# A change to a kernel

A Trainium2 kernel in raw Bass. Each change is traced through the code before it is run; then its result is given, and at the end why.

## The inputs

From the reference program:

~~~python
D_MODEL = 2048
BATCH = 1
SEQ = 256
DEPTH = 1
PLE_DIM = 256
EPS = 1e-6
CONV_CH = D_MODEL // 4
CONV_WIDTH = 31
GLA_HEADS = 4
GLA_DV = D_MODEL // 16
GLA_DK = GLA_DV // 2
GLA_GATE_RANK = 16
GLA_TAU = 16.0
GLA_CHUNK = 64
MOBA_HEADS = 8
MOBA_HD = D_MODEL // 16
MOBA_BLOCK = 256
MOBA_TOPK = 3
MOBA_Q_CHUNK = 64
N_BRANCH = 3
FFN_DIM = ((8 * D_MODEL // 3 + 255) // 256) * 256
FFN_CONV_WIDTH = 3
IN_SIZES = (2 * CONV_CH,
            GLA_HEADS * GLA_DK,
            GLA_HEADS * GLA_DK,
            GLA_HEADS * GLA_DV,
            GLA_HEADS * GLA_DV,
            GLA_GATE_RANK,
            MOBA_HEADS * MOBA_HD,
            MOBA_HEADS * MOBA_HD,
            MOBA_HEADS * MOBA_HD)
IN_COLS = sum(IN_SIZES)
kernel_name = "hybrid_conformer_gla_moba_block"
_drawn_inputs = setup_inputs
def setup_inputs(seed: int = 0) -> dict:
    key = jax.random.key(seed)
    ks = jax.random.split(key, 32)
    L, D, F = DEPTH, D_MODEL, FFN_DIM
    def w(k, shape, fan_in):
        return jax.random.normal(k, shape, jnp.float32) * (fan_in ** -0.5)
    def gain(k, shape):
        return 1.0 + 0.05 * jax.random.normal(k, shape, jnp.float32)
    def bias(k, shape):
        return 0.01 * jax.random.normal(k, shape, jnp.float32)
    return {
        "x": jax.random.normal(ks[0], (BATCH, SEQ, D), jnp.float32),
        "p": jax.random.normal(ks[1], (DEPTH, BATCH, SEQ, PLE_DIM), jnp.float32),
        "norm_mix_g": gain(ks[2], (L, D)),
        "w_in": w(ks[3], (L, D, IN_COLS), D),
        "conv_w": w(ks[4], (L, CONV_WIDTH, CONV_CH), CONV_WIDTH),
        "conv_b": bias(ks[5], (L, CONV_CH)),
        "conv_ln_g": gain(ks[6], (L, CONV_CH)),
        "conv_ln_b": bias(ks[7], (L, CONV_CH)),
        "w_conv_out": w(ks[8], (L, CONV_CH, D), CONV_CH),
        "gla_w_a2": w(ks[9], (L, GLA_GATE_RANK, GLA_HEADS * GLA_DK), GLA_GATE_RANK),
        "gla_b_a": bias(ks[10], (L, GLA_HEADS * GLA_DK)),
        "gla_norm_g": gain(ks[11], (L, GLA_DV)),
        "w_gla_out": w(ks[12], (L, GLA_HEADS * GLA_DV, D), GLA_HEADS * GLA_DV),
        "moba_q_norm_g": gain(ks[13], (L, MOBA_HD)),
        "moba_k_norm_g": gain(ks[14], (L, MOBA_HD)),
        "w_moba_out": w(ks[15], (L, MOBA_HEADS * MOBA_HD, D), MOBA_HEADS * MOBA_HD),
        "w_gate": w(ks[16], (L, D, N_BRANCH * D), D),
        "b_gate": bias(ks[17], (L, N_BRANCH * D)),
        "w_out": w(ks[18], (L, D, D), D),
        "norm_ffn_g": gain(ks[19], (L, D)),
        "w_up": w(ks[20], (L, D, 2 * F), D),
        "ffn_conv_w": w(ks[21], (L, FFN_CONV_WIDTH, 2 * F), FFN_CONV_WIDTH),
        "w_down": w(ks[22], (L, F, D), F),
        "norm_ple_g": gain(ks[23], (L, D)),
        "w_ple_gate": w(ks[24], (L, D, D), D),
        "w_ple": w(ks[25], (L, PLE_DIM, D), PLE_DIM),
    }
def setup_inputs(seed=0):
    import zlib
    import numpy as np
    out = dict(_drawn_inputs(seed))
    spreads = {}
    factors = {'conv_b': 8.0,
     'conv_ln_g': 3.001,
     'conv_ln_b': 27.555,
     'gla_b_a': 22.222,
     'gla_norm_g': 3.374,
     'moba_q_norm_g': 8.0,
     'moba_k_norm_g': 8.0,
     'b_gate': 8.0,
     'norm_ple_g': 26.56}
    for name, (base, spread) in spreads.items():
        noise = np.random.default_rng([zlib.crc32(name.encode()), seed]).standard_normal(out[name].shape)
        drawn = base * np.exp(spread * noise) if base else spread * noise
        out[name] = __import__('jax').numpy.asarray(drawn.astype(out[name].dtype))
    for name, factor in factors.items():
        out[name] = (out[name] * factor).astype(out[name].dtype)
    return out
~~~

## The kernel

This version passes the check below. Parts that the changes do not touch are left out, as marked.

~~~python
import numpy as np
import concourse.bass as bass
from concourse import mybir
F32 = mybir.dt.float32
F32R = mybir.dt.float32r
ALU = mybir.AluOpType
ACT = mybir.ActivationFunctionType
AX_X = mybir.AxisListType.X
P = 128
D = 2048
S = 256
TT = S // P
# ... lines 13 to 22 left out
RING = 4
W = 512
CH = 1024
QD = 4
C_VAL, C_GATE, C_QK, C_GV, C_GR, C_GA, C_MQ, C_MK, C_MV = 0, 512, 1024, 1536, 2048, 2560, 2576, 3600, 4624
GROUPS = []
def _plan():
    c = 0
    for name, count, chunks in (("val", 1, 8), ("gate", 1, 8), ("qk", 1, 8), ("alow", 1, 2),
                                ("gv", 1, 8), ("gr", 1, 8), ("mq", 1, 8), ("mk", 1, 8),
                                ("mq2", 1, 8), ("mk2", 1, 8), ("mv", 2, 8), ("yA", 4, 2),
                                ("gA", 4, 8), ("yB", 4, 2), ("gB", 4, 8), ("yC", 4, 4),
# ... lines 35 to 39 left out
UP1 = _plan()
PAIRS1, PAIRS2 = 6, 5
K1, K2 = PAIRS1 * QD, PAIRS2 * QD
DOWN1 = UP1 + 16 * PAIRS1
UP2 = DOWN1 + 4 * K1 // 2
DOWN2 = UP2 + 16 * PAIRS2
# ... lines 46 to 53 left out
FIRST = {(name, g): c0 for name, g, c0, _ in GROUPS}
# ... lines 55 to 57 left out
DECAY_CHUNKS = range(FIRST["alow", 0], LAST["alow", 0] + 1)
# ... lines 59 to 64 left out
MOBA = FIRST["yB", 0] - 4
# ... lines 66 to 71 left out
U_F = U_X1 + 4
U_X2 = U_F + PAIRS1 + PAIRS2
# ... lines 74 to 77 left out
class Down:
    def __init__(self, c0, steps, sevens, eights, unit0, stationaries, before):
        self.c0, self.steps, self.sevens = c0, steps, sevens
        self.size = 2 * steps
        self.unit0 = unit0
        self.made = stationaries
        self.g0 = before.g0 + 2 if before else 0
        self.t0 = before.t0 + sum(len(s) for s in before.sevens) if before else 0
# ... lines 86 to 101 left out
    def number(self, g, s):
        return self.t0 + sum(len(v) for v in self.sevens[:g]) + self.sevens[g].index(s)
    def through(self, g):
        return self.t0 + sum(len(v) for v in self.sevens[:g + 1])
FIRST_DOWN = Down(DOWN1, K1 // 2, ((4, 6, 8, 10), (3, 5, 7, 9)), ((0, 2, 4, 6, 8, 9, 10, 11),) * 2, U_F, 3, None)
SECOND_DOWN = Down(DOWN2, K2 // 2, ((4, 6, 8), (5, 7)), ((0, 2, 4, 6, 7, 8, 9), (0, 2, 4, 5, 6, 7, 8, 9)), U_F + PAIRS1, 4, FIRST_DOWN)
FORM_BLOCKS = 12
SEVEN_STEPS = SECOND_DOWN.through(1)
def trunk(nc, x, p, norm_mix_g, w_in, conv_w, conv_b, conv_ln_g, conv_ln_b, w_conv_out,
          gla_w_a2, gla_b_a, gla_norm_g, w_gla_out, moba_q_norm_g, moba_k_norm_g, w_moba_out,
          w_gate, b_gate, w_out, norm_ffn_g, w_up, ffn_conv_w, w_down,
# ... lines 113 to 123 left out
    raw = new("raw", [P, RING, CH])
    w_hi = new("w_hi", [P, RING, CH], F32R)
    w_lo = new("w_lo", [P, RING, CH], F32R)
# ... lines 127 to 200 left out
    t_sum = ar("t_sum", [P, 3, W], 0)
# ... lines 202 to 216 left out
    def sem(name):
        return nc.alloc_semaphore(name)
    chunk_landed = [sem(f"chunk_landed{i}") for i in range(RING)]
    chunk_high, chunk_split, chunk_used = sem("chunk_high"), sem("chunk_split"), sem("chunk_used")
    taken = [sem("taken0"), sem("taken1")]
    unit_full, unit_high, unit_split = sem("unit_full"), sem("unit_high"), sem("unit_split")
# ... lines 223 to 230 left out
        sem(n) for n in ("gain_turned", "gain_ready", "par_turned", "par_ready"))
    ssq_ready = sem("ssq_ready")
    xq_turned = sem("xq_turned")
    rx_ready = sem("rx_ready")
    glu_ready, glu_turned, glu_taken = sem("glu_ready"), sem("glu_turned"), sem("glu_taken")
    gqk_turned, gqk_ready = sem("gqk_turned"), sem("gqk_ready")
    gr_ready = sem("gr_ready")
    rs_spread, decay_bias_landed = sem("rs_spread"), sem("decay_bias_landed")
    act_step, dve_step, pool_step = sem("act_step"), sem("dve_step"), sem("pool_step")
    alow_copied = sem("alow_copied")
    la_sums, la_abs, la_exp, la_ready = sem("la_sums"), sem("la_abs"), sem("la_exp"), sem("la_ready")
    bc_sums, bc_ready = sem("bc_sums"), sem("bc_ready")
    conv_ready, mean_sums, xc_ready, xcsq_ready, var_sums, yh_ready, ytanh_ready = (
        sem(n) for n in ("conv_ready", "mean_sums", "xc_ready", "xcsq_ready", "var_sums", "yh_ready", "ytanh_ready"))
    xcsq_folded = sem("xcsq_folded")
    norm_sums, k_scaled, qk_turned, qk_taken = (sem(n) for n in ("norm_sums", "k_scaled", "qk_turned", "qk_taken"))
    exps_wanted, exps_ready, level_ready, level_sums, att_ready = (
        sem(n) for n in ("exps_wanted", "exps_ready", "level_ready", "level_sums", "att_ready"))
    gla_o, gla_osq, gla_r, gla_squares, gla_turned = (
        sem(n) for n in ("gla_o", "gla_osq", "gla_r", "gla_squares", "gla_turned"))
    sc_sums, sc_ready, sc_exp, pr_ready, pr_turned, pT_ready, pv_sums = (
        sem(n) for n in ("sc_sums", "sc_ready", "sc_exp", "pr_ready", "pr_turned", "pT_ready", "pv_sums"))
    gate_ready, gate_merged = sem("gate_ready"), sem("gate_merged")
    bias_landed = [sem("bias_landed0"), sem("bias_landed1")]
    m_turned = sem("m_turned")
    p_turned = sem("p_turned")
    x_turned = sem("x_turned")
    tap_ready, cg_ready, tg_ready = sem("tap_ready"), sem("cg_ready"), sem("tg_ready")
    r2_ready, pg_ready, out_ready = sem("r2_ready"), sem("pg_ready"), sem("out_ready")
# ... lines 260 to 270 stand in the diff
        return u + 1 - U_A
    def unit_dst(u):
        if u == U_A:
            return a_hi[:], a_lo[:], 4
        if u == U_B:
            return o_hi[:], o_lo[:], 4
        if u < U_P:
            return c_hi[:, u - U_C:u - U_C + 1, :], c_lo[:, u - U_C:u - U_C + 1, :], 1
        if u == U_P:
            return p_hi[:], p_lo[:], 2
        if u < U_X1:
            k = 4 * (u - U_M)
            return m_hi[:, k:k + 4, :], m_lo[:, k:k + 4, :], 4
        raise AssertionError(u)
    def decay_chunk(c):
        j = c - FIRST["alow", 0]
        return wa_both[:, 8 * j:8 * j + 8, :, :], raw[:, c % RING, :].rearrange("p (k n) -> p k n", k=8)[:, :, 0:GLA_RANK]
    def tokens(a):
        return a[:].rearrange("p (t j) s -> p t (j s)", t=TT)
    def turned(g):
        return (fa if g % 2 == 0 else fb)[:].rearrange("p b (j s) -> p (b j) s", j=2)
    def input_slot(k):
        e = k // 2
        return turned(e)[:, 2 * (k % 2) + (e // 2) % 2, :]
    def wait_taken(eng, n):
        eng.wait_ge(taken[n % 2], n // 2 + 1)
    NG_UP1 = N_STRAIGHT
    NG_DOWN1 = NG_UP1 + 2 * PAIRS1
    NG_UP2 = NG_DOWN1 + 4
    NG_DOWN2 = NG_UP2 + 2 * PAIRS2
# ... lines 301 to 308 left out
    X_HALF = 3 * (SECOND_DOWN.g0 + 2) + 1
    def ple_turned(g):
        return acc[0] if g == 1 else turned(g)
    def seven_steps():
        for st, kt0 in ((FIRST_DOWN, 0), (SECOND_DOWN, K1)):
            for g in range(2):
                for s in st.sevens[g]:
                    c = st.c0 + g * st.size + 2 * s
                    row, col = (kt0 + 2 * st.pair_of[g, s]) * P, 2 * g * W
                    yield st.number(g, s), c, row, col
# ... lines 319 to 321 left out
    def _(sp):
        def chunk(c, src, k, i=None, step=0):
            if i is not None:
                sp.wait_ge(chunk_split, i * step + (c - RING + 1))
            elif c >= RING:
                sp.wait_ge(chunk_split, c - RING + 1)
            sp.dma_start(raw[:, c % RING, :].rearrange("p (k n) -> p k n", k=k),
                         src.rearrange("(k p) n -> p k n", p=P)).then_inc(chunk_landed[c % RING], 16)
# ... lines 330 to 332 left out
        for name, g, c0, n in GROUPS:
            if name == "gate":
                sp.dma_start(bias[:, 0, 0:S], gla_b_a[0].unsqueeze(0).broadcast_to([P, S])).then_inc(decay_bias_landed, 16)
            if name == "gB" and g == 1:
                sp.wait_ge(chunk_used, FIRST["gB", 0])
                sp.dma_start(ptok[:], p[0, 0].rearrange("(t p) n -> p t n", p=P)).then_inc(p_landed, 16)
            if name in ("gA", "gB", "gC"):
                k = 4 * "ABC".index(name[1]) + g
                if k >= 2:
                    wait_taken(sp, NUMBER["g" + "ABC"[(k - 2) // 4], (k - 2) % 4])
                sp.dma_start(bias[:, k % 2, :], b_gate[0, k * W:(k + 1) * W].unsqueeze(0).broadcast_to([P, W])).then_inc(bias_landed[k % 2], 16)
            for j in range(n):
                c = c0 + j
                if c == 0:
                    first = raw[:, 0, :].rearrange("p (k n) -> p k n", k=2)
                    for k in range(2):
                        rows_k = slice(k * P, (k + 1) * P)
                        sp.dma_start(xtok[:, :, rows_k], x[0, :, rows_k].rearrange("(t p) n -> p t n", p=P)).then_inc((first_x, x_landed[0])[k], 16)
                        sp.dma_start(first[:, k, :], wi[rows_k, C_VAL:C_VAL + W]).then_inc((first_landed, chunk_landed[0])[k], 16)
                    continue
                if c < START:
                    k = slice(2 * c * P, 2 * c * P + 2 * P)
                    sp.dma_start(xtok[:, :, k], x[0, :, k].rearrange("(t p) n -> p t n", p=P)).then_inc(x_landed[c], 16)
                if name in cols:
                    chunk(c, wi[j * 256:(j + 1) * 256, cols[name]:cols[name] + W], 2)
                elif name == "alow":
                    chunk(c, wi[j * 1024:(j + 1) * 1024, C_GA:C_GA + P], 8)
                elif name == "mv":
                    chunk(c, wi[j * 256:(j + 1) * 256, C_MV + g * W:C_MV + (g + 1) * W], 2)
                elif name in ("gA", "gB", "gC"):
                    col = "ABC".index(name[1]) * D + g * W
                    chunk(c, wg[j * 256:(j + 1) * 256, col:col + W], 2)
                else:
                    w = {"yA": w_conv_out, "yB": w_gla_out, "yC": w_moba_out, "wout": w_out, "ple": w_ple}[name][0]
                    chunk(c, w[j * 256:(j + 1) * 256, g * W:(g + 1) * W], 2)
        def up(c0, pairs, pair0):
            with sp.Fori(0, pairs) as i:
                for part in range(2):
                    for j in range(8):
# ... lines 372 to 377 stand in the diff
                c, row, col = st.c0 + k, (kt0 + 2 * st.pair_of[g, s]) * P, (2 * g + side) * W
                if side and st.is_seven(k):
# ... lines 380 to 391 stand in the diff
        down(FIRST_DOWN, 0)
        up(UP2, PAIRS2, PAIRS1)
        down(SECOND_DOWN, K1)
        for g in range(4):
            for j in range(8):
                chunk(GATE_AT[g] + j, w_ple_gate[0][j * 256:(j + 1) * 256, g * W:(g + 1) * W], 2)
            if g >= 2:
                chunk(GATE_AT[g] + 8, w_ple[0][:, g * W:(g + 1) * W], 2)
        for g in range(4):
            for t in range(TT):
                if t == 0 or g == 3:
                    sp.wait_ge(out_ready, g + t + 1)
                sp.dma_start(out[0, t * P:(t + 1) * P, g * W:(g + 1) * W], fin[:, g, t, :]).then_inc(out_landed[g % 2], 16)
        for s in range(2):
            sp.wait_ge(out_landed[s], 16 * 2 * TT)
    @block.gpsimd
    def _(pool):
        nc.gpsimd.memset(ones[:], 1.0).then_inc(pool_step, 1)
        nc.gpsimd.memset(small[:, 15:16], -0.5).then_inc(pool_step, 1)
        pool.wait_ge(pool_step, 2)
        nc.gpsimd.affine_select(out=ident[:], in_=ones[:], compare_op=ALU.is_equal, fill=0.0, base=0,
                                pattern=[[-1, P]], channel_multiplier=1).then_inc(consts, 1)
        def rsqrt(n, cols, at=0):
            pool.wait_ge(ms_ready, n)
            nc.gpsimd.tensor_tensor(ms[:, at:at + cols], ms[:, at:at + cols], small[:, 15:16].to_broadcast([P, cols]),
                                    ALU.pow).then_inc(rs_ready, 1)
        n = 2
# ... lines 419 to 425 left out
        pool.wait_ge(chunk_used, 2)
# ... lines 427 to 434 left out
        n += 1
        pool.wait_ge(pool_step, n)
        blocks = tri[:].rearrange("p (b n) -> p b n", n=GLA_CHUNK)
        nc.gpsimd.affine_select(out=blocks, in_=blocks, compare_op=ALU.is_ge, fill=0.0, base=0,
                                pattern=[[-GLA_CHUNK, P // GLA_CHUNK], [0, GLA_CHUNK]],
                                channel_multiplier=1).then_inc(pool_step, 1)
        n += 1
        pool.wait_ge(pool_step, n)
        nc.gpsimd.affine_select(out=tri[:], in_=tri[:], compare_op=ALU.is_ge, fill=0.0, base=0,
                                pattern=[[1, P]], channel_multiplier=-1).then_inc(pool_step, 1)
        n += 1
        nc.gpsimd.memset(masks[:], 1.0).then_inc(pool_step, 1)
        n += 1
        for i in range(7):
            half = 1 << i
            v = masks[:, i, :].rearrange("p (b l) -> p b l", l=half)
            pool.wait_ge(pool_step, n)
            nc.gpsimd.affine_select(out=v, in_=v, compare_op=ALU.is_ge, fill=0.0, base=0,
                                    pattern=[[-2 * half, P // (2 * half)], [0, half]],
                                    channel_multiplier=1).then_inc(pool_step, 1)
            n += 1
            pool.wait_ge(pool_step, n)
            nc.gpsimd.affine_select(out=v, in_=v, compare_op=ALU.is_ge, fill=0.0, base=half - 1,
                                    pattern=[[2 * half, P // (2 * half)], [0, half]],
                                    channel_multiplier=-1).then_inc(pool_step if i < 6 else consts, 1)
            n += 1
# ... lines 461 to 478 stand in the diff
            nc.tensor.matmul(dst, stat_hi, mov_hi, start=first, stop=False, skip_group_check=True)
            nc.tensor.matmul(dst, stat_hi, mov_lo, start=False, stop=False, skip_group_check=True)
            return nc.tensor.matmul(dst, stat_lo, mov_hi, start=False, stop=last, skip_group_check=True)
        def wide_chunk(c, part, kt, first, last, low_first, i, step):
            pe.wait_ge(chunk_split, i * step + (c + 1))
            tiles = [(k, j, slice(k * W + j * P, k * W + (j + 1) * P)) for k in range(2) for j in range(QD)]
            def joined():
                for k, j, w in tiles:
                    mm = nc.tensor.matmul(wide[part][:, j, :], w_hi[:, c % RING, w], h_both[:, kt + k, :, :].rearrange("p h s -> p (h s)"),
                                          start=first and k == 0, stop=last and low_first and k == 1, skip_group_check=True)
                return mm
            def low():
                for k, j, w in tiles:
                    mm = nc.tensor.matmul(wide[part][:, j, S:2 * S], w_lo[:, c % RING, w], h_hi[:, kt + k, :],
                                          start=False, stop=last and not low_first and k == 1, skip_group_check=True)
                return mm
            if low_first:
                low()
                mm = joined()
            else:
                joined()
                mm = low()
            mm.then_inc(chunk_used, 1)
        def token_chunk(c, s, a_h, a_l, kt, first, last, i=None, step=0):
            pe.wait_ge(chunk_split, c + 1 if i is None else i * step + (c + 1))
            dst = flat(acc[s])
            for t in range(TT):
                for k in range(2):
# ... lines 507 to 509 left out
                    nc.tensor.matmul(o, sh, w_hi[:, c % RING, w], start=first and k == 0, stop=False, skip_group_check=True)
                    nc.tensor.matmul(o, sh, w_lo[:, c % RING, w], start=False, stop=False, skip_group_check=True)
                    mm = nc.tensor.matmul(o, sl, w_hi[:, c % RING, w], start=False, stop=last and k == 1, skip_group_check=True)
                if c in (END - 2, END - 1) and t < TT - 1:
                    mm.then_inc(tile0_sums, 1)
            mm.then_inc(chunk_used, 1)
# ... lines 516 to 568 left out
        def opening_chunk(c):
            dst = flat(acc[0])
            o = [dst[:, t * W:(t + 1) * W] for t in range(TT)]
            for k in range(2):
# ... lines 573 to 579 left out
                for t in range(TT):
                    nc.tensor.matmul(o[t], h_hi[:, kt, t * P:(t + 1) * P], w_hi[:, c % RING, w], start=kt == 0, stop=False, skip_group_check=True)
                pe.wait_ge(input_low, kt + 1)
                for t in range(TT):
                    nc.tensor.matmul(o[t], h_lo[:, kt, t * P:(t + 1) * P], w_hi[:, c % RING, w], start=False, stop=False, skip_group_check=True)
                if kt == 0:
                    turn_input(1)
            for k in range(2):
# ... lines 588 to 591 left out
                for t in range(TT):
                    mm = nc.tensor.matmul(o[t], h_hi[:, 2 * c + k, t * P:(t + 1) * P], w_lo[:, c % RING, k * W:(k + 1) * W],
                                          start=False, stop=False, skip_group_check=True)
            mm.then_inc(chunk_used, 1)
# ... lines 596 to 645 left out
        def probs_v(h):
# ... lines 647 to 650 left out
            else:
                pe.wait_ge(unit_full, filled(U_C + h - 1))
# ... lines 653 to 661 left out
        def turn_m(g):
            pe.wait_ge(unit_full, filled(U_M + g))
# ... lines 664 to 670 left out
        for c in range(UP1):
# ... lines 672 to 686 left out
            elif name == "alow":
# ... lines 688 to 692 left out
                mm.then_inc(chunk_used, 1)
# ... lines 694 to 696 left out
            elif name == "yB":
# ... lines 698 to 759 left out
            if c == GLA + 48:
                pe.wait_ge(unit_full, filled(U_B))
# ... lines 762 to 769 left out
            if c == FIRST["gC", 0] + 4:
# ... lines 771 to 800 left out
        def eight(st, g, s):
            base, pair_ = banks(g)[0], st.pair_of[g, s]
            if g == 0:
                pe.wait_ge(unit_split, st.unit0 + pair_ // 2 + 1)
            for side in range(2):
                c = st.c0 + g * st.size + 2 * s + side
                pe.wait_ge(chunk_split, c + 1)
                for t in range(TT):
                    o = psum[:, base + 2 * t + side, :]
                    for k in range(2):
                        w = slice(k * W, (k + 1) * W)
                        a = slice(t * P, (t + 1) * P)
                        mm = products(o, f_hi[:, 2 * pair_ + k, a], f_lo[:, 2 * pair_ + k, a], w_hi[:, c % RING, w], w_lo[:, c % RING, w],
                                      s == 0 and k == 0, s == st.steps - 1 and k == 1)
                mm.then_inc(chunk_used, 1)
        def seven(st, g, s, own_free):
            u = st.sevens[g].index(s)
            n_, (base, own) = st.number(g, s), banks(g)
            first, last = u == 0, u == len(st.sevens[g]) - 1
            c = st.c0 + g * st.size + 2 * s
            one, two = slice(0, W), slice(W, 2 * W)
# ... lines 822 to 827 left out
            def loaded(c_, w):
                return w_hi[:, c_ % RING, w], w_lo[:, c_ % RING, w]
            def summed(j):
                return t_hi[:, j, :], t_lo[:, j, :]
            if g == 0:
                pe.wait_ge(unit_split, st.unit0 + u + 1)
                pe.wait_ge(form_split, st.form0 + u + 1)
            pe.wait_ge(chunk_split, c + 1)
            products(psum[:, base, :], *kept(kb, low), *loaded(c, two), False, False)
            if first:
                own_free(g)
            products(psum[:, own, :], *kept(ka, low), *loaded(c, one), first, last).then_inc(chunk_used, 1)
            pe.wait_ge(chunk_split, c + 2)
            products(psum[:, base + 1, :], *made(2), *loaded(c + 1, two), False, False)
            products(psum[:, own + 3, :], *(made(3) if st.made == 4 else kept(ka, high_)), *loaded(c + 1, one), first, last).then_inc(chunk_used, 1)
            pe.wait_ge(t_split, n_ + 1)
            products(psum[:, own + 1, :], *made(0), *summed(0), first, last)
            products(psum[:, own + 2, :], *made(1), *summed(1), first, last)
            products(psum[:, base + 2, :], *kept(kb, high_), *summed(2), False, False).then_inc(t_used, 1)
# ... lines 847 to 852 left out
        up(UP1, PAIRS1, NG_UP1, True)
        for g in range(2):
            pe.wait_ge(taken[banks(g)[0] // 4], NG_DOWN1 // 2 + g)
            for s in range(FIRST_DOWN.steps):
                if s in FIRST_DOWN.sevens[g]:
                    seven(FIRST_DOWN, g, s, first_own)
                else:
                    eight(FIRST_DOWN, g, s)
        up(UP2, PAIRS2, NG_UP2, False)
        for g in range(2):
            pe.wait_ge(taken[banks(g)[0] // 4], NG_DOWN2 // 2 + g)
            for s in range(SECOND_DOWN.steps):
                if s in SECOND_DOWN.sevens[g]:
                    seven(SECOND_DOWN, g, s, second_own)
                else:
                    eight(SECOND_DOWN, g, s)
# ... lines 869 to 894 left out
    def _(act):
# ... lines 896 to 900 left out
        def high(c, i=None, step=0):
            highs[0] = c + 1 if i is None else i * step + (c + 1)
            if i is None:
                act.wait_ge(chunk_landed[c % RING], 16 * (c // RING + 1))
                if c >= RING:
                    act.wait_ge(chunk_used, c - RING + 1)
            else:
                act.wait_ge(chunk_landed[c % RING], i * (16 * step // RING) + 16 * (c // RING + 1))
                act.wait_ge(chunk_used, i * step + (c - RING + 1))
            if i is None and c in DECAY_CHUNKS:
                dst, src = decay_chunk(c)
                A.copy(dst[:, :, 0, :], src).then_inc(chunk_high, 1)
            else:
                A.copy(w_hi[:, c % RING, :], raw[:, c % RING, :]).then_inc(chunk_high, 1)
        def unit_to_high(u, src, dst, need=None):
            act.wait_ge(unit_full, filled(u) if need is None else need)
# ... lines 917 to 923 left out
        for c in range(START):
            if c > 2:
                high(c)
            for k in (2 * c, 2 * c + 1):
                act.wait_ge(xq_turned, k + 1)
                A.mul(h_hi[:, k, :], input_slot(k), par[:, R_MIX + k:R_MIX + k + 1]).then_inc(input_high, 1)
                if k == 0:
                    act.wait_ge(first_landed, 16)
                    A.copy(w_hi[:, 0, 0:W], raw[:, 0, 0:W]).then_inc(first_high, 1)
                if k == 1:
                    act.wait_ge(chunk_landed[0], 16)
                    A.copy(w_hi[:, 0, W:2 * W], raw[:, 0, W:2 * W]).then_inc(chunk_high, 1)
            if c == 1:
                act.wait_ge(chunk_landed[1], 16)
                A.copy(w_hi[:, 1, 0:W], raw[:, 1, 0:W]).then_inc(first_high, 1)
                A.copy(w_hi[:, 1, W:2 * W], raw[:, 1, W:2 * W]).then_inc(chunk_high, 1)
# ... lines 940 to 962 left out
        def take(number, dst, src, scale=None):
            if scale is None:
                return A.copy(dst, src).then_inc(taken[number % 2], 1)
            return A.mul(dst, src, scale).then_inc(taken[number % 2], 1)
        def take_scaled(number, dst, col):
            src = tokens(acc[number % 2])
            for t in range(TT):
                last = A.mul(dst[:, t, :], src[:, t, :], rx[:, col + t:col + t + 1])
            return last
        def each_token(func, dst, src, col):
            for t in range(TT):
                last = A.activation(dst[:, t, :], src[:, t, :], func, scale=rx[:, col + t:col + t + 1])
            return last
        for c in range(START, UP1 + 12):
            high(c)
            e = c - RING
            if c - 3 in GROUP_AT and GROUP_AT[c - 3][0] == "ple":
                e = c - 3
            if e in GROUP_AT and e == LAST[GROUP_AT[e][:2]] and not (GROUP_AT[e][0] == "ple" and e == c - RING):
# ... lines 982 to 984 left out
                if name == "ple":
                    act.wait_ge(chunk_used, e + 1)
# ... lines 987 to 1012 left out
                elif name in ("yB", "yC"):
                    if name == "yB" and g == 0:
# ... lines 1015 to 1093 left out
            if c == FIRST["gC", 0] + 9:
# ... lines 1095 to 1106 left out
        def low_part(k, dst, i, used):
            act.wait_ge(chunk_used, used)
            earlier()
            A.copy(dst[:, :, 2:], wide[k][:, :, S:2 * S]).then_inc(low_sums, 1)
        def taps0(src, dst, col, i, need):
            act.wait_ge(up_scaled, need)
            earlier()
            for j in range(QD):
                last = A.mul(dst[:, j, :], src[:, j, 2:2 + S], fw[:, 2, bass.ds(i * QD + (col + j), 1)])
            last.then_inc(tap_ready, 1)
        def up_pair(i, c0, pair0, u0, forms, take_over=None):
# ... lines 1118 to 1126 left out
            for k in range(15, 20):
                if take_over is None or k < 16:
                    high(c0 + k, i, 16)
                else:
                    take_over(k - 16)
            low_part(1, upv, i, i * 16 + (c0 + 16))
            for k in range(20, 28):
                if take_over is None:
                    high(c0 + k, i, 16)
                else:
                    take_over(k - 16)
                if k == 20:
                    taps0(upv, cv, FT + 4 * pair0, i, i * 2 + (2 * pair0 + 2))
                if k == 22:
                    earlier()
                    unit_to_high(0, full[:, 0, :, :], f_hi[:, bass.ds(i * QD, QD), :], need=i + (filled(u0) - 4))
                    if forms:
                        act.wait_ge(form_full, i + (forms.form0 + 1))
                        A.copy(form_hi[:, bass.ds(i * forms.made, forms.made), :], form[:, 0:forms.made, :]).then_inc(form_high, 1)
        def down_high(st, k):
            if not st.is_seven(k):
                high(st.c0 + k)
                return
            g, s, side = st.place(k)
            n_ = st.number(g, s)
            if side:
# ... lines 1153 to 1159 stand in the diff
        def seven_out(st, g):
            own = banks(g)[1]
            act.wait_ge(t_used, st.through(g))
            if st.g0 + g:
                act.wait_ge(x_step, 3 * (st.g0 + g))
            A.copy(p1m[:, 0, :], psum[:, own, :])
            A.mul(q7m[:, 0:W], psum[:, own + 3, :], -1.0)
            A.copy(q7m[:, W:2 * W], psum[:, own + 3, :]).then_inc(seven_copied, 1)
        def first_high_(k):
            down_high(FIRST_DOWN, k)
        def second_high(k):
            down_high(SECOND_DOWN, k)
        with act.Fori(0, FIRST_DOWN.forms) as i:
            up_pair(i, UP1, 0, U_F, FIRST_DOWN)
        for i in range(FIRST_DOWN.forms, PAIRS1):
            up_pair(i, UP1, 0, U_F, None, first_high_ if i == PAIRS1 - 1 else None)
        for k in range(12, 2 * FIRST_DOWN.size + 12):
            first_high_(k)
            if k in FIRST_DOWN.seven_out:
                earlier()
                seven_out(FIRST_DOWN, FIRST_DOWN.seven_out[k])
        with act.Fori(0, SECOND_DOWN.forms) as i:
            up_pair(i, UP2, PAIRS1, U_F + PAIRS1, SECOND_DOWN)
        for i in range(SECOND_DOWN.forms, PAIRS2):
            up_pair(i, UP2, PAIRS1, U_F + PAIRS1, None, second_high if i == PAIRS2 - 1 else None)
        for c in range(DOWN2 + 12, END + 4):
# ... lines 1186 to 1190 left out
            if k in SECOND_DOWN.seven_out:
                earlier()
                seven_out(SECOND_DOWN, SECOND_DOWN.seven_out[k])
            for g, at_ in enumerate((SECOND_DOWN.size + 6, SECOND_DOWN.size + 8, 2 * SECOND_DOWN.size + 4, 2 * SECOND_DOWN.size + 6)):
# ... lines 1195 to 1200 left out
            for g in range(3):
                if c == PLEG + 8 * g + (13 if g == 0 else 11):
                    number = NG_PLEG + g
                    act.wait_ge(chunk_used, PLEG + 8 * g + 8)
# ... lines 1205 to 1212 left out
        for t in range(TT):
            if t == 0:
                act.wait_ge(tile0_sums, 1)
            else:
                act.wait_ge(chunk_used, GATE_AT[3] + 8)
# ... lines 1218 to 1220 left out
    def _(dve):
        V = nc.vector
# ... lines 1223 to 1231 left out
        def split(c, i=None, step=0):
            splits[0] = c + 1 if i is None else i * step + (c + 1)
            dve.wait_ge(chunk_high, c + 1 if i is None else i * step + (c + 1))
            if i is None and c in DECAY_CHUNKS:
                dst, src = decay_chunk(c)
                V.tensor_tensor(dst[:, :, 1, :], src, dst[:, :, 0, :].bitcast(F32), ALU.subtract).then_inc(chunk_split, 1)
            else:
                V.tensor_tensor(w_lo[:, c % RING, :], raw[:, c % RING, :], w_hi[:, c % RING, :].bitcast(F32),
# ... lines 1240 to 1250 left out
        def first_half(w, high_done, split_done):
            dve.wait_ge(high_done, 1)
            V.tensor_tensor(w_lo[:, 0, w], raw[:, 0, w], w_hi[:, 0, w].bitcast(F32), ALU.subtract).then_inc(split_done, 1)
# ... lines 1254 to 1266 left out
        def x_add(g, last_chunk, number):
            dve.wait_ge(chunk_used, last_chunk + 1)
# ... lines 1269 to 1277 left out
        def gate_sum(k, last_chunk, number):
            dve.wait_ge(chunk_used, last_chunk + 1)
# ... lines 1280 to 1311 left out
        def level_exponents(n):
# ... lines 1313 to 1315 left out
            if n < 8:
                b = bc[:].rearrange("p (b two l) -> p b two l", two=2, l=half)
                e = ex[:].rearrange("p (b two l) -> p b two l", two=2, l=half)
# ... lines 1319 to 1334 left out
        def level_scale(n):
            dve.wait_ge(exps_ready, n)
            dve.wait_ge(level_sums, n)
            if n < 8:
                half = 1 << (n - 1)
                for h in range(2):
                    r = slice(64 * h, 64 * h + 64)
                    q, e = (a[r, 0:2 * S].rearrange("p (x two l) -> p x two l", two=2, l=half)[:, :, 1, :] for a in (gqk, ex))
# ... lines 1343 to 1348 left out
        def level_add(n):
# ... lines 1350 to 1366 left out
            dst = att[:, 0:8, :].rearrange("p m t -> p (m t)").rearrange("p (x two l) -> p x two l", two=2, l=half)[:, :, 1, :]
# ... lines 1368 to 1374 left out
        for c in range(START, UP1 + 12):
# ... lines 1376 to 1397 left out
            if c == LAST["alow", 0] + RING:
                earlier()
                dve.wait_ge(chunk_used, LAST["alow", 0] + 1)
# ... lines 1401 to 1409 left out
            if c == DECAY + 4:
# ... lines 1411 to 1413 left out
                m, n_ = ex[:].rearrange("p (t n) -> p t n", t=TT), lqk[:, 0:2 * S].rearrange("p (t n) -> p t n", t=TT)
                dve.wait_ge(decay_bias_landed, 16)
                for t in range(TT):
                    last = V.scalar_tensor_tensor(n_[:, t, :], z[:, t, :], rx[:, t:t + 1], bias[:, 0, 0:S], ALU.mult, ALU.add)
                step(last)
                sync()
                step(V.tensor_scalar(m, n_, 0.0, None, ALU.min))
                sync()
                step(V.tensor_scalar(n_, n_, 0.0, None, ALU.max))
# ... lines 1423 to 1471 left out
            if c == GLA + 2:
                earlier()
                dve.wait_ge(ytanh_ready, 1)
                V.scalar_tensor_tensor(full[:, U_A % 2, :, :], tanhg[:], 1.0, val[:], ALU.add, ALU.mult).then_inc(unit_full, 1)
# ... lines 1476 to 1502 left out
            if c == GLA + 50:
# ... lines 1504 to 1506 left out
                V.tensor_tensor(full[:, U_B % 2, :, :].rearrange("p j s -> p (j s)").rearrange("p (t n) -> p t n", n=GLA_DV),
                                gr[:].rearrange("p j s -> p (j s)").rearrange("p (t n) -> p t n", n=GLA_DV),
                                ms[:, 0:8].unsqueeze(2).broadcast_to([P, 8, GLA_DV]), ALU.mult).then_inc(unit_full, 1)
# ... lines 1510 to 1537 left out
            if i % 4 == 3 and 15 <= i < 15 + 4 * HEADS:
# ... lines 1539 to 1541 left out
                V.tensor_copy(full[:, (U_C + h) % 2, 0, :], fb[:, 1, 0:S]).then_inc(unit_full, 1)
# ... lines 1543 to 1545 left out
            for b in range(3):
                for g in range(4):
# ... lines 1548 to 1552 left out
                    if c == LAST[name, g] + (6 if b < 2 else 4):
# ... lines 1554 to 1558 left out
                        else:
# ... lines 1560 to 1563 left out
                            else:
                                V.tensor_tensor(tokens(full[:, (U_M + g) % 2, :, :]), merged[:, :, q], yb[:, :, q],
                                                ALU.add).then_inc(unit_full, 1)
# ... lines 1567 to 1569 left out
            if c == FIRST["gC", 0] + 8:
                earlier()
                dve.wait_ge(p_turned, 1)
                V.tensor_copy(full[:, U_P % 2, 0:2, :].rearrange("p j s -> p (j s)"), fa[:, 0, :]).then_inc(unit_full, 1)
            if c == FIRST["gC", 0] + 10:
# ... lines 1575 to 1583 left out
            if c == UP1 + 3:
                earlier()
                x_mean(5)
            if c == UP1 + 10:
# ... lines 1588 to 1595 left out
        def up_pair(i, c0, group0, pair0, u0, d0, forms, take_over=None):
            def later(k):
                if take_over is None:
# ... lines 1599 to 1606 left out
            def conv(src, dst, col, taps):
                dve.wait_ge(tap_ready, i * 2 + taps)
                for j in range(QD):
                    last = V.scalar_tensor_tensor(dst[:, j, :], src[:, j, 1:1 + S], fw[:, 1, bass.ds(i * QD + (col + j), 1)],
                                                  dst[:, j, :], ALU.mult, ALU.add)
                last.then_inc(dve_step, 1)
            def conv2(src, dst, col, count, done):
                dve.wait_ge(dve_step, i * 2 + count)
                for j in range(QD):
                    last = V.scalar_tensor_tensor(dst[:, j, :], src[:, j, 0:S], fw[:, 0, bass.ds(i * QD + (col + j), 1)],
# ... lines 1617 to 1640 left out
            if forms:
                a11, a21, a12, a22 = (full[:, 0, 2 + j, t * P:(t + 1) * P] for j in range(2) for t in range(TT))
                s3 = a21 if forms.made == 3 else form[:, 3, :]
                n2 = i * 2 + 2 * forms.form0
                V.tensor_tensor(full[:, 0, :, :], cg[:], cv[:], ALU.mult).then_inc(form_step if forms.made == 3 else unit_full, 1)
                if forms.made == 3:
                    dve.wait_ge(form_step, n2 + 1)
                    V.tensor_tensor(form[:, 0, :], a21, a22, ALU.subtract)
                    V.tensor_tensor(s3, a21, a11, ALU.subtract).then_inc(unit_full, 1)
                    dve.wait_ge(unit_full, i + (filled(u0) - 4))
                else:
                    dve.wait_ge(unit_full, i + (filled(u0) - 4))
                    V.tensor_tensor(form[:, 0, :], a21, a22, ALU.subtract)
                    V.tensor_tensor(s3, a21, a11, ALU.subtract).then_inc(form_step, 1)
                    dve.wait_ge(form_step, n2 + 1)
                V.tensor_tensor(form[:, 1, :], a22, s3, ALU.subtract).then_inc(form_step, 1)
                dve.wait_ge(form_step, n2 + 2)
                V.tensor_tensor(form[:, 2, :], a12, form[:, 1, :], ALU.subtract).then_inc(form_full, 1)
            else:
                V.tensor_tensor(full[:, 0, :, :], cg[:], cv[:], ALU.mult).then_inc(unit_full, 1)
            later(23)
            earlier()
            dve.wait_ge(unit_high, i + (u0 + 1))
            V.tensor_tensor(f_lo[:, bass.ds(i * QD, QD), :], full[:, 0, :, :], f_hi[:, bass.ds(i * QD, QD), :].bitcast(F32),
                            ALU.subtract).then_inc(unit_split, 1)
            if forms:
                m = bass.ds(i * forms.made, forms.made)
                dve.wait_ge(form_high, i + (forms.form0 + 1))
                V.tensor_tensor(form_lo[:, m, :], form[:, 0:forms.made, :], form_hi[:, m, :].bitcast(F32),
# ... lines 1670 to 1676 stand in the diff
                split(c)
# ... lines 1678 to 1695 stand in the diff
                if n_:
                    dve.wait_ge(t_used, n_)
                V.tensor_tensor(t_lo[:], t_sum[:], t_hi[:].bitcast(F32), ALU.subtract).then_inc(t_split, 1)
        added = [0]
        def x_sum(g, v, w):
            if added[0]:
                dve.wait_ge(x_step, added[0])
            ins = V.tensor_tensor(v, v, w, ALU.add)
            ins.then_inc(x_step, 1)
            added[0] += 1
            return ins
        def seven_banks(st, g):
            own = banks(g)[1]
            dve.wait_ge(t_used, st.through(g))
            dve.wait_ge(seven_copied, st.g0 + g + 1)
            V.tensor_tensor(p1m[:, 1, :], p1m[:, 0, :], psum[:, own + 2, :], ALU.subtract).then_inc(seven_step, 1)
            dve.wait_ge(seven_step, st.g0 + g + 1)
            V.tensor_tensor(q5m[:], psum[:, own + 1, :], p1m[:, 1, :], ALU.subtract).then_inc(taken[own // 4], 1)
        def seven_adds(st, g, j):
            col = 2 * g * W
            if j == 0:
                dve.wait_ge(taken[banks(g)[1] // 4], (NG_DOWN1, NG_DOWN2)[st.g0 // 2] // 2 + g + 1)
                x_sum(g, xtok[:, :, col + W:col + 2 * W], q5m[:].unsqueeze(1).broadcast_to([P, TT, W]))
            if j == 1:
                x_sum(g, xtok[:, :, col:col + W], p1m[:])
            if j == 2:
                x_sum(g, xtok[:, 1, col:col + 2 * W], q7m)
        def eight_banks(st, g, half=None):
            base, col = banks(g)[0], 2 * g * W
            dve.wait_ge(chunk_used, st.c0 + (g + 1) * st.size)
            dve.wait_ge(x_step, added[0])
            n0, n1 = (0, 2) if half is None else (half, half + 1)
            v = xtok[:, :, col + n0 * W:col + n1 * W].rearrange("p t (b n) -> p t b n", n=W)
# ... lines 1729 to 1735 left out
        def down_outputs(st, k):
# ... lines 1737 to 1746 left out
            if k in st.eight_out:
                earlier()
                g = st.eight_out[k]
                if g and st is SECOND_DOWN:
# ... lines 1751 to 1754 left out
        def first_split_(k):
            down_split(FIRST_DOWN, k)
        def second_split(k):
            down_split(SECOND_DOWN, k)
        with dve.Fori(0, FIRST_DOWN.forms) as i:
            up_pair(i, UP1, NG_UP1, 0, U_F, d0, FIRST_DOWN)
        for i in range(FIRST_DOWN.forms, PAIRS1):
            up_pair(i, UP1, NG_UP1, 0, U_F, d0, None, first_split_ if i == PAIRS1 - 1 else None)
        d0 += 2 * PAIRS1
        for k in range(12, 2 * FIRST_DOWN.size + 12):
            first_split_(k)
            down_outputs(FIRST_DOWN, k)
# ... lines 1767 to 1769 left out
        with dve.Fori(0, SECOND_DOWN.forms) as i:
            up_pair(i, UP2, NG_UP2, PAIRS1, U_F + PAIRS1, d0, SECOND_DOWN)
        for i in range(SECOND_DOWN.forms, PAIRS2):
            up_pair(i, UP2, NG_UP2, PAIRS1, U_F + PAIRS1, d0, None, second_split if i == PAIRS2 - 1 else None)
        d0 += 2 * PAIRS2
        steps[0] = d0
        for c in range(DOWN2 + 12, END + 5):
# ... lines 1777 to 1779 left out
            down_outputs(SECOND_DOWN, k)
            if PLEG + 12 <= c:
                earlier()
            for g, at_ in enumerate((SECOND_DOWN.size + 7, SECOND_DOWN.size + 9, 2 * SECOND_DOWN.size + 4, 2 * SECOND_DOWN.size + 7)):
# ... lines 1784 to 1804 left out
            if c == PLEG + 29:
                cols = slice(2 * W, 3 * W)
                dve.wait_ge(chunk_used, PLE2 + 1)
# ... lines 1808 to 1815 left out
        for t in range(TT):
            if t == 0:
                dve.wait_ge(tile0_sums, 2)
            else:
                dve.wait_ge(chunk_used, END)
# ... lines 1821 to 1825 left out
_INS = ["x", "p", "norm_mix_g", "w_in", "conv_w", "conv_b", "conv_ln_g", "conv_ln_b", "w_conv_out",
        "gla_w_a2", "gla_b_a", "gla_norm_g", "w_gla_out", "moba_q_norm_g", "moba_k_norm_g", "w_moba_out",
        "w_gate", "b_gate", "w_out", "norm_ffn_g", "w_up", "ffn_conv_w", "w_down",
        "norm_ple_g", "w_ple_gate", "w_ple"]
def kernel(**inputs):
# ... lines 1831 to 1834 left out
    for name in _INS:
        a = np.ascontiguousarray(inputs[name])
        arrays[f"in_{name}"] = a
        args.append(nc.dram_tensor(f"in_{name}", a.shape, mybir.dt.from_np(a.dtype), kind="ExternalInput").ap())
    out = nc.dram_tensor("out_0", (1, S, D), F32, kind="ExternalOutput").ap()
# ... lines 1840 to 1842 left out
~~~

## The check

Each version is built for the chip and then run in the instruction-level simulator with its race detector on. The run must end, and the outputs must be finite and agree with the reference within bounds. A version can fail by a data race, a semaphore race, a deadlock, NaN or inf, wrong values, a read of memory that it has not written, or a refusal by the build. The simulator fills memory that was never written with NaN and refuses most reads of bytes that still belong to an earlier tile.

## Change 1, to the kernel above

~~~diff
--- before.py
+++ after.py
@@ -260,11 +260,11 @@
     tile0_sums, tile_gate, gate_halved = sem("tile0_sums"), sem("tile_gate"), sem("gate_halved")
     cv_ready = sem("cv_ready")
     form_step, form_full, form_high, form_split = sem("form_step"), sem("form_full"), sem("form_high"), sem("form_split")
-    first_landed_, third_landed = sem("first_landed_"), sem("third_landed")
-    copied, added_up = sem("copied"), sem("added_up")
-    first_sums = nc.dram_tensor("first_sums", (SEVEN_STEPS, P, W), F32).ap()
+    t_landed, third_landed = sem("t_landed"), sem("third_landed")
+    prepared, third_ready = sem("prepared"), sem("third_ready")
+    t_sums = nc.dram_tensor("t_sums", (SEVEN_STEPS, P, 3 * W), F32).ap()
     third_sums = nc.dram_tensor("third_sums", (SEVEN_STEPS, P, W), F32).ap()
-    t_summed, t_step, t_high, t_split, t_used = sem("t_summed"), sem("t_step"), sem("t_high"), sem("t_split"), sem("t_used")
+    t_high, t_split, t_used = sem("t_high"), sem("t_split"), sem("t_used")
     seven_copied, seven_step, x_step, pads_ready = sem("seven_copied"), sem("seven_step"), sem("x_step"), sem("pads_ready")
     rB_taken, low_sums, up_scaled = sem("rB_taken"), sem("low_sums"), sem("up_scaled")
     def filled(u):
@@ -372,6 +372,8 @@
                         chunk(c0 + 8 * part + j,
                               w_up[0][j * 256:(j + 1) * 256, bass.ds(i * W + (part * FFN + pair0 * W), W)],
                               2, i, 16)
+        def kt_pairs(st):
+            return PAIRS1 if st is FIRST_DOWN else PAIRS2
         def down(st, kt0):
             for k in range(2 * st.size):
                 g, s, side = st.place(k)
@@ -380,12 +382,15 @@
                     n_ = st.number(g, s)
                     sp.wait_ge(chunk_split, c - RING + 1)
                     sp.dma_start(raw[:, c % RING, W:2 * W], w_down[0][row + P:row + 2 * P, col:col + W]).then_inc(chunk_landed[c % RING], 16)
-                    sp.wait_ge(added_up, 32 * (n_ + 1))
+                    sp.wait_ge(third_ready, 32 * (n_ + 1))
                     sp.dma_start(raw[:, c % RING, 0:W], third_sums[n_]).then_inc(third_landed, 16)
                     if n_:
                         sp.wait_ge(t_high, n_)
                         sp.wait_ge(t_split, n_)
-                    sp.dma_start(t_sum[:, 0, :], first_sums[n_]).then_inc(first_landed_, 16)
+                    sp.wait_ge(prepared, 96 * (n_ + 1))
+                    if n_ == st.t0:
+                        sp.wait_ge(unit_full, filled(st.unit0 + kt_pairs(st) - 1) - 4)
+                    sp.dma_start(t_sum[:].rearrange("p b n -> p (b n)"), t_sums[n_]).then_inc(t_landed, 16)
                 else:
                     chunk(c, w_down[0][row:row + 2 * P, col:col + W], 2)
         up(UP1, PAIRS1, 0)
@@ -461,18 +466,28 @@
         rsqrt(1, TT)
         for k, (cols, first) in enumerate(((8, 0), (8, 0), (TT, STAT_CONV), (8, 0), (8, 0), (8, 0), (TT, 0), (TT, 0))):
             rsqrt(2 + k, cols, first)
-            if k == 6:
-                for n_, c, row, col in seven_steps():
+            for n_, c, row, col in seven_steps():
+                begin, apart, behind = (FIRST["yB", 0] + 8, 14, 5) if n_ < SECOND_DOWN.t0 else (UP1 + 12, 28, 6)
+                if k == behind:
                     up_, down_ = slice(row, row + P), slice(row + P, row + 2 * P)
                     one, two = slice(col, col + W), slice(col + W, col + 2 * W)
-                    st = FIRST_DOWN if n_ < SECOND_DOWN.t0 else SECOND_DOWN
-                    start_, apart = (UP1 + 12, 10) if st is FIRST_DOWN else (UP2 + 4, 12)
-                    pool.wait_ge(chunk_used, start_ + apart * (n_ - st.t0))
-                    pool.dma_start(first_sums[n_], w_down[0][up_, one]).then_inc(copied, 16)
-                    pool.dma_start(third_sums[n_], w_down[0][up_, two]).then_inc(copied, 16)
-                    pool.wait_ge(copied, 32 * (n_ + 1))
-                    pool.dma_start(first_sums[n_], w_down[0][up_, two], accum_op=ALU.add).then_inc(added_up, 16)
-                    pool.dma_start(third_sums[n_], w_down[0][down_, two], accum_op=ALU.add).then_inc(added_up, 16)
+                    n3 = n_ if n_ < SECOND_DOWN.t0 else n_ - SECOND_DOWN.t0
+                    w, t1, t2, t4 = w_down[0], *(t_sums[n_, :, i * W:(i + 1) * W] for i in range(3))
+                    pool.wait_ge(chunk_used, begin + apart * n3)
+                    pool.dma_start(t1, w[up_, one]).then_inc(prepared, 16)
+                    pool.dma_start(third_sums[n_], w[up_, two]).then_inc(third_ready, 16)
+                    pool.wait_ge(prepared, 96 * n_ + 16)
+                    pool.dma_start(t1, w[up_, two], accum_op=ALU.add).then_inc(prepared, 16)
+                    pool.wait_ge(third_ready, 32 * n_ + 16)
+                    pool.dma_start(third_sums[n_], w[down_, two], accum_op=ALU.add).then_inc(third_ready, 16)
+                    pool.wait_ge(prepared, 96 * n_ + 32)
+                    pool.dma_start(t2, t1).then_inc(prepared, 16)
+                    pool.wait_ge(prepared, 96 * n_ + 48)
+                    pool.dma_start(t2, w[down_, two], accum_op=ALU.add).then_inc(prepared, 16)
+                    pool.wait_ge(prepared, 96 * n_ + 64)
+                    pool.dma_start(t4, t2).then_inc(prepared, 16)
+                    pool.wait_ge(prepared, 96 * n_ + 80)
+                    pool.dma_start(t4, w[down_, one], accum_op=ALU.add).then_inc(prepared, 16)
     @block.tensor
     def _(pe):
         def products(dst, stat_hi, stat_lo, mov_hi, mov_lo, first, last):
@@ -1153,7 +1168,7 @@
                 act.wait_ge(third_landed, 16 * (n_ + 1))
             high(st.c0 + k)
             if side:
-                act.wait_ge(t_summed, n_ + 1)
+                act.wait_ge(t_landed, 16 * (n_ + 1))
                 if n_:
                     act.wait_ge(t_used, n_)
                 A.copy(t_hi[:], t_sum[:]).then_inc(t_high, 1)
@@ -1670,7 +1685,6 @@
                                 ALU.subtract).then_inc(form_split, 1)
             for k in range(24, 28):
                 later(k)
-        t_steps = [0]
         def down_split(st, k):
             c = st.c0 + k
             if not st.is_seven(k):
@@ -1678,18 +1692,6 @@
                 return
             g, s, side = st.place(k)
             n_ = st.number(g, s)
-            if not side:
-                b21, b22 = (raw[:, (c + h) % RING, W:2 * W] for h in range(2))
-                dve.wait_ge(chunk_landed[c % RING], 16 * (c // RING + 1))
-                dve.wait_ge(chunk_landed[(c + 1) % RING], 16 * ((c + 1) // RING + 1))
-                if n_:
-                    dve.wait_ge(t_high, n_)
-                    dve.wait_ge(t_split, n_)
-                dve.wait_ge(first_landed_, 16 * (n_ + 1))
-                V.tensor_tensor(t_sum[:, 1, :], t_sum[:, 0, :], b22, ALU.add).then_inc(t_step, 1)
-                t_steps[0] += 1
-                dve.wait_ge(t_step, t_steps[0])
-                V.tensor_tensor(t_sum[:, 2, :], t_sum[:, 1, :], b21, ALU.add).then_inc(t_summed, 1)
             split(c)
             if side:
                 dve.wait_ge(t_high, n_ + 1)
~~~

### Trace

1. Hunks in diff order.
- Declarations: `first_landed_`, `copied`, `added_up`, `t_summed` and `t_step` go. `t_landed`, `prepared` and `third_ready` come. DRAM `first_sums` becomes `t_sums` (13, 128, 1536).
- SP: `kt_pairs` is added. The seven branch waits `third_ready`, `prepared` and, once per Down, `unit_full`, then loads all of `t_sum`.
- Pool: eight DMAs per seven step instead of four, at `k == 5` for n 0..7 and `k == 6` for n 8..12, with new `chunk_used` thresholds.
- ACT: `t_landed` replaces `t_summed`.
- DVE: the two additions that made `t_sum[:, 1]` and `t_sum[:, 2]` go, with their waits and `t_steps`.

2. Values. The old first slot was `w[up_, one] + w[up_, two]`. The old second slot added `b22`, which is `raw[(c+1) % RING, W:2W]`, loaded from `w_down[0][row + P:row + 2P, col:col + W]` with the side-1 column: down rows, column two. The old third slot added `b21`, which is the second half of chunk c: down rows, column one. New: t1 = up/one + up/two, t2 = t1 + down/two, t4 = t2 + down/one. The unpacking binds t1, t2, t4 to slots 0, 1, 2. Slots, operands and addition order agree. `third_sums` is still up/two + down/two.

3. Is each DRAM link ordered? Per n, `prepared` receives 6 × 16 = 96. For n = 0: t1 is written and 16 awaited; t1 is accumulated and 32 awaited; t2 is copied from t1 and 48 awaited; t2 is accumulated and 64 awaited; t4 is copied and 80 awaited; t4 is accumulated to 96. For n = 7 the base is 672 and the last value 768; for n = 12, 1152 and 1248. The Trainium skill's DMA page warns that an accumulate beside another access of its bytes loses data, and that only the full count shows landing. Each wait here precedes the dependent DMA, so each link closes. `third_ready` runs 32n, +16, +32; its accumulate follows `32 * n_ + 16`.

4. Can a count be met by the wrong DMA? At n = 1, the t4 accumulate of n = 0 may be in flight beside the t1 write. The wait for 112 from a base of 80 needs both sixteens, so Pool's own waits hold. `third_ready` at 32 + 16 likewise needs both. SP's wait for 96 could abstractly be met by 80 plus the sixteen of n = 1's first DMA. The next Pool DMA follows only `chunk_used` at begin + 14, which does not await the last accumulate. By the next Pool wait, though, 112 is required, so the exposure is confined to the moment between the two. SP reaches n = 0 only at DOWN1 + 9 = UP1 + 105. The UP1 chunks it follows come long after Pool's first-set thresholds, so by then the count has gone far past 96. For n = 7 the next increment waits for `rsqrt(8)` and `chunk_used` UP1 + 12. The former `added_up` carried the same kind of overlap between successive n on one Pool queue. This leaves a strictness risk in the detector, not a stale read on the simulated schedule.

5. Does moving work to `k == 5` block Pool? After `rsqrt(7)`, Pool waits for `FIRST["yB", 0] + 8 + 14 * n`, highest at +106. From yB the printed groups give 8 + 32 + 16 chunks; `gC` (4 × 8) and `wout` (4 × 8) follow from how they are loaded, about 120 before UP1, although part of the plan is left out. The next request, `rsqrt(8)`, has two columns and belongs to the norm after the x additions; `x_mean(5)` stands at `UP1 + 3`. So the chunks Pool waits for are used without it. The second set waits for UP1 + 12 + 28 × 0..4, last UP1 + 124, which is chunk 28 of DOWN1. The first-set sums needed there were all issued earlier, and `rsqrt(9)` is the norm after DOWN2. No cycle appears.

6. Does the new SP wait on `unit_full` close a cycle? For FIRST_DOWN the target is `filled(U_F + 5) - 4`. ACT uses `i + (filled(u0) - 4)` for unit i, so i = 5 gives the same number. For SECOND_DOWN, `unit0 + 5 - 1` gives i = 4, the last trip. The first seven has s = 4, so its chunks are k = 8 and 9. SP stops at k = 9 having issued chunks 0..8 and both halves of 9. In the last pair DVE takes down chunk k-16: the product with `.then_inc(unit_full, 1)` stands before `later(23)`, which is chunk 7. ACT's `taps0` stands at k == 20, chunk 4. PE's use of the early chunks needs `unit_split` only for early pairs. Everything the product needs is already issued, so the wait clears.

7. Is `t_sum` free when the DMA writes all 6 KiB? `t_sum` sits at arena offset 0, and what shares those bytes is left out. Formerly only the first 2 KiB was written by DMA there; the other two slots were written by DVE at chunk 8, after the product. The new wait requires completion of the product that reads `cg` and `cv`, the last arithmetic on the up pair's working tiles; `tap_ready` and `dve_step` put the ACT taps and convolutions ahead of it. `full` is read afterwards by ACT and by DVE's `f_lo` subtraction; its placement is not printed, and only an overlap with it would matter. Later sevens are guarded by `t_high >= n_` and `t_split >= n_`, which cover both readers of the previous content. For n = 8 the values 8 and 8 apply, plus `unit_full`.

8. Removed waits. DVE dropped `chunk_landed` for c and c+1. `split(c)` waits `chunk_high`, which ACT raises after `chunk_landed`, and for side 1 also after `third_landed`. DVE reads `t_sum` only after `t_high >= n_ + 1`, which follows ACT's `act.wait_ge(t_landed, 16 * (n_ + 1))`. One `t_landed` DMA is in flight at a time, since the next awaits `t_split`. No `raw` reader remains outside `chunk_split`, so slot reuse closes. `t_hi` still waits `t_used`, and DVE keeps the same wait for `t_lo`.

9. Legality. Both accumulates and copies are issued on gpsimd; the Trainium skill's DMA page ties accumulate to SWDGE. All operands are fp32 without a cast. `t_sums[n_]` is [128, 1536] and so is the flattened `t_sum`. Each slot slice is [128, 512], matching `w[up_, one]`. No printed line uses a removed name. Semaphores fall by two. SBUF does not grow.

10. Weighing. Sums, counts, slot reuse and progress close on printed lines. The riskiest new access is the DMA into all of `t_sum` at the first seven, closed by `sp.wait_ge(unit_full, filled(st.unit0 + kt_pairs(st) - 1) - 4)`, with the hidden arena neighbours as remaining doubt. Next is the shared `prepared` count. The forecast is a pass.

Verdict before the run: it passes the check (chance of passing: 80 in 100).

### Result

The version failed with a semaphore race.

~~~text
SemaphoreRace: SP (I-936) waits for semaphore $211 prepared >= 768, which can be met by Pool (I-1475) (incremented it to 768) and also by Pool (I-1475) (incremented it to 768), Pool (I-1479) (incremented it to 784), Pool (I-1482) (incremented it to 800), Pool (I-1486) (incremented it to 816), Pool (I-1488) (incremented it to 832), Pool (I-1490) (incremented it to 848), Pool (I-1492) (incremented it to 864), Pool (I-1494) (incremented it to 880), Pool (I-1497) (incremented it to 896), Pool (I-1501) (incremented it to 912), Pool (I-1503) (incremented it to 928), Pool (I-1505) (incremented it to 944), Pool (I-1507) (incremented it to 960), Pool (I-1509) (incremented it to 976), Pool (I-1512) (incremented it to 992), Pool (I-1516) (incremented it to 1008), Pool (I-1518) (incremented it to 1024), Pool (I-1520) (incremented it to 1040), Pool (I-1522) (incremented it to 1056), Pool (I-1524) (in
~~~

## Trying a fix

Step 4 found this overlap: SP's `prepared` 768 is n = 7; I-1475 is its last t4 accumulate, I-1479 (784) n = 8's t1 write, issued without awaiting 768. The list is cut. Pool must await each n's 96, and `third_ready`'s 32, before the next n.

~~~diff
--- before.py
+++ after.py
@@ -489,4 +489,6 @@
                     pool.wait_ge(prepared, 96 * n_ + 80)
                     pool.dma_start(t4, w[down_, one], accum_op=ALU.add).then_inc(prepared, 16)
+                    pool.wait_ge(prepared, 96 * (n_ + 1))
+                    pool.wait_ge(third_ready, 32 * (n_ + 1))
     @block.tensor
     def _(pe):
~~~

Every increment toward n + 1 is now issued after Pool has seen all increments for n, so 784 follows 768 and each later pair is ordered likewise. The counts are six and two sixteens per n. The waits name only DMAs already issued, so no cycle appears. The remaining risk is a second fault hidden behind this one, above all the full `t_sum` load over arena neighbours that are not printed. A pass is likely. Chance of passing: 83 in 100.

The patched version passed the check.

The run confirms that waiting for step n's 96 before step n + 1 removes the race; the patched version was not run on a chip. The patch cures the fault and keeps all eight DMAs of each step. It gives up the overlap of a step's last accumulate with the next step's first writes. The `third_ready` wait was not tested alone, so the run does not show that it was needed.

## Why change 1 failed

The deciding rule is the checker's: unless the waiter has already learned that the count is reached, a DMA increment that a wait did not count is safe only when it is ordered after the wait or after the increments that the wait counted. The Trainium skill's DMA page gives the reason: with two DMAs in flight on one semaphore, completions of the later can fill the earlier count. Before the change, SP waited on `added_up`, and Pool's wait on `copied` stood between the accumulates of successive steps.

On a chip the page permits a stale `t_sums[7]` read, but only if the accumulate lags far behind its issue. Not run, so the harm is unclear.

The trace in hindsight. Step 4 went wrong. It saw that the wait "could abstractly be met by 80 plus the sixteen of n = 1's first DMA", then dismissed this as "a strictness risk in the detector, not a stale read on the simulated schedule". It took a late SP for an ordering. The `chunk_used` waits order Pool after PE, not after Pool's own last accumulate or after SP's wait; the long lead is only timing, and the check includes semaphore races on their own.

The step also leaned on `added_up`. There Pool's wait on `copied` came between one step's accumulates and the next step's; in change 1 the next `prepared` DMA follows the last accumulate with no wait for a DMA between them. So that semaphore's passing was no proof for `prepared`.

The message names n = 7, not n = 0. Likely SP had by then learned of the earlier counts through `rs_ready`, which Pool raises in `rsqrt(8)` after its wait for 752; the lines that would carry this to SP are partly left out.

Step 10's claim that the counts close is false for the same reason. Step 3's chain inside one n holds; the link from one n to the next was open.

To carry over. When several DMAs of successive steps share one semaphore and another engine waits for a step's total, check that every increment of a later step is ordered after that wait or after all the increments that the total counts. A wait by the issuer for the full total before the next step's first DMA on that semaphore is one way. A distance in chunks or a late consumer does not replace such an ordering.
